# A change to a kernel

A Trainium2 kernel in raw Bass. Each change is traced through the code before it is run; then its result is given, and at the end why.

## The inputs

From the reference program:

~~~python
D_MODEL = 1024
BATCH = 1
SEQ = 256
DEPTH = 1
FOX_HEADS = 8
FOX_HEAD_DIM = 128
FOX_WIDTH = FOX_HEADS * FOX_HEAD_DIM
FOX_BLOCK = 128
GDN_HEADS = 8
GDN_HEAD_K = 128
GDN_HEAD_V = 128
GDN_K_WIDTH = GDN_HEADS * GDN_HEAD_K
GDN_V_WIDTH = GDN_HEADS * GDN_HEAD_V
GDN_CONV = 4
GDN_CONV_CH = 2 * GDN_K_WIDTH + GDN_V_WIDTH
GDN_CHUNK = 64
D_FF = 2816
FFN_CONV = 3
EPS = 1e-6
IN_SIZES = (FOX_WIDTH, FOX_WIDTH, FOX_WIDTH, FOX_HEADS,
            GDN_K_WIDTH, GDN_K_WIDTH, GDN_V_WIDTH, GDN_HEADS, GDN_HEADS, GDN_V_WIDTH,
            D_MODEL, D_MODEL)
D_IN = sum(IN_SIZES)
DEPTH_2 = 4
N_MIXERS = 3
D_FF_2 = 4 * D_MODEL
RMS_EPS = 1e-6
Q_BLOCK = 128
N_BUCKETS = 32
MAX_DISTANCE = 128
N_BIAS_HEADS = 16
A_HEADS = 16
A_HEAD_DIM = 64
IDX_HEADS = 8
IDX_DIM = 64
TOPK_MAX = 256
A_IN = A_HEADS * A_HEAD_DIM + 2 * A_HEAD_DIM + IDX_HEADS * IDX_DIM + IDX_DIM + IDX_HEADS
B_HEADS = 16
B_KV_HEADS = 4
B_HEAD_DIM = 64
WINDOW = 128
C_HEADS = 16
C_Q_RANK = 256
C_KV_RANK = 128
def setup_inputs(seed=0):
    out = dict(first_inputs(seed))
    for name, value in second_inputs(seed + 1).items():
        if name != "x":
            out[name + "_2"] = value
    return out
def setup_inputs(seed=0):
    import zlib
    import numpy as np
    out = dict(_drawn_inputs(seed))
    spreads = {}
    factors = {'a_q_gain_2': 8.0,
     'a_k_gain_2': 8.0,
     'b_q_gain_2': 8.0,
     'b_k_gain_2': 8.0,
     'c_q_a_gain_2': 8.0,
     'c_kv_a_gain_2': 7.903,
     'c_q_gain_2': 8.0,
     'c_k_gain_2': 8.0}
    for name, (base, spread) in spreads.items():
        noise = np.random.default_rng([zlib.crc32(name.encode()), seed]).standard_normal(out[name].shape)
        drawn = base * np.exp(spread * noise) if base else spread * noise
        out[name] = __import__('jax').numpy.asarray(drawn.astype(out[name].dtype))
    for name, factor in factors.items():
        out[name] = (out[name] * factor).astype(out[name].dtype)
    return out
~~~

## The kernel

This version passes the check below. Parts that the changes do not touch are left out, as marked.

~~~python
from contextlib import ExitStack
import numpy as np
import concourse.bass as bass
from concourse import mybir
P = 128
F32 = mybir.dt.float32
F32R = mybir.dt.float32r
I32 = mybir.dt.int32
ALU = mybir.AluOpType
ACT = mybir.ActivationFunctionType
AX = mybir.AxisListType.X
S = 256
NT = S // P
D = 1024
KD = D // P
# ... lines 16 to 18 left out
COLS = 512
# ... lines 20 to 44 left out
def build(nc, x, norm_mix, w_in, fox_f_bias, gdn_conv_w, gdn_a_log, gdn_dt_bias, gdn_norm,
# ... lines 46 to 52 left out
    with ctx:
# ... lines 54 to 58 left out
        def sem(name):
            if name not in sems:
                sems[name] = ctx.enter_context(nc.semaphore("s_" + name))
            return sems[name]
# ... lines 63 to 69 left out
        hTh = hT[:, :, 0, :]
        hTl = hT[:, :, 1, :]
# ... lines 72 to 75 left out
        ident = sb("ident", [P, P])
        tri = sb("tri", [P, P])
        sgt = sb("sgt", [P, P])
# ... lines 79 to 89 left out
        pts_t = sb("pts", [P, 4, 3 * P])
        def slot(n, width=SLOT, off=0):
            return A[:, n * SLOT + off:n * SLOT + off + width]
# ... lines 93 to 95 left out
        def up(t, w=COLS):
            return UP[:, t * COLS:t * COLS + w]
        def acc(n, w=COLS, off=0):
            return AC[:, n * COLS + off:n * COLS + off + w]
        def tpb(n, w=COLS, off=0):
            return TP[:, n * COLS + off:n * COLS + off + w]
        def bank(g, t, w=COLS):
            if g in out_first:
                return acc(2 + t, w)
            return up(t, w) if g % 2 == 0 else acc(t, w)
# ... lines 106 to 152 left out
        items = []
# ... lines 154 to 162 left out
        def two_blocks(view, c0, k_tiles=KD):
# ... lines 164 to 195 left out
        blk_gv = two_blocks(w_in_v, gq0 + 2 * D)
        blk_gqkv = blk_gq + blk_gk + blk_gv
        blk_fqk = two_blocks(w_in_v, fox_q) + two_blocks(w_in_v, fox_k)
# ... lines 199 to 251 left out
        def blk_free(g):
            return sem(f"bank_pair_free_{g % 2}")
# ... lines 254 to 286 left out
        r_tok = small(2)
# ... lines 288 to 300 left out
        fm_blocks = blk_gqkv + blk_fqk
        tk_done = sem("tk_done")
        ft_done = sem("ft_done")
# ... lines 304 to 310 stand in the diff
        feat = lambda n: slot(n).rearrange("p (h s) -> p h s", s=S)
        def a_core():
            def half(h):
# ... lines 314 to 359 left out
        qk_done = sem("qk_pair_done")
# ... lines 361 to 380 left out
        CQ, CK, CV, VP, DA, DT, TI, TT, MISC = 0, 1, 2, 3, 4, 5, 6, 7, 8
        unit = lambda n: slot(n).rearrange("p (u s) -> p u s", s=P)
        GATE = X[:, :, :].rearrange("p t (h e) -> p (t h) e", e=P)
        group = lambda n, g: slot(n)[:, g * COLS:(g + 1) * COLS]
        kdec = slot(MISC, 1024, 1024).rearrange("p (h s) -> p h s", s=P)
# ... lines 386 to 388 left out
        def first_b(g):
            return (Bm if g < 2 else Bm_more)[:, g % 2, :]
        Us = slot(TI).rearrange("p (u s) -> p u s", s=P)
        W = P // 2
# ... lines 393 to 401 stand in the diff
        ge = small(48).rearrange("p (t n) -> p t n", t=NT)
        gu = small(48).rearrange("p (t n) -> p t n", t=NT)
        gl = small(32).rearrange("p (t n) -> p t n", t=NT)
        beta = small(16).rearrange("p (t n) -> p t n", t=NT)
        lf = small(16).rearrange("p (t n) -> p t n", t=NT)
        gg = small(16).rearrange("p (t n) -> p t n", t=NT)
        gc = small(16)
        kd = small(8)
        eg = small(8)
        nbeg = small(8)
        nr = small(32)
# ... lines 413 to 430 left out
        def upto(engine, name, value):
            engine.wait_ge(sem(name), value)
# ... lines 433 to 445 left out
        def ready(engine, n, half=1):
# ... lines 447 to 459 left out
        def evacuated(engine, it):
            g = gid(it)
            engine.wait_ge(blk_free(g), g // 2 + 1)
# ... lines 463 to 465 left out
        def accumulated(engine, it):
            kind, c0 = items[it][0:2]
            engine.wait_ge(spl_free, c0 + (len(items[it][2]) if kind == "block" else 8 * items[it][3]))
        def rms_index(n):
            return rms_order.index(n)
        def gates_exp_act(act, A_):
            upto(act, "g_pre", 1)
# ... lines 473 to 479 stand in the diff
                    t, h = divmod(4 * g + i, H1)
                    last = A_(unit(VP)[:, 4 * g + i, :], tpb(g % 2, P, i * P), ACT.Copy, scale=beta[:, t, h:h + 1])
                last.then_inc(sem("vp_done"), 1)
            upto(act, "gc_done", 1)
            A_(kd, gc[:, 8:16], ACT.Exp)
# ... lines 485 to 513 stand in the diff
            for g in range(2):
                upto(act, "pu_done", g + 1)
                A_(slot(TI, COLS, g * COLS), up(g), ACT.Copy).then_inc(sem("uc_done"), 1)
            beta_v(2)
            for g in range(2):
                upto(act, "ps_done", g + 1)
                A_(slot(CV, COLS, 1024 + g * COLS), acc(g), ACT.Copy).then_inc(sem("sc_done"), 1)
            beta_v(3)
            for g in range(2):
                upto(act, "po_done", g + 1)
                A_(slot(DA, COLS, g * COLS), acc(2 + g), ACT.Copy).then_inc(sem("oc_done"), 1)
# ... lines 525 to 530 left out
            for g in range(2):
                upto(act, "pu_done", 2 + g + 1)
                A_(slot(TI, COLS, (2 + g) * COLS), acc(g), ACT.Copy).then_inc(sem("uc_done"), 1)
# ... lines 534 to 553 left out
        def latent_act(act, A_, b, read_block, ahead, highs):
# ... lines 555 to 560 left out
            act.wait_ge(blk_free(gid(b["lat"])), gid(b["lat"]) // 2 + 1)
# ... lines 562 to 584 left out
            for j in range(4):
# ... lines 586 to 594 left out
                read_block(q[j], lambda t: Q3[:, t * 1536 + j * w:t * 1536 + (j + 1) * w], w, lat_ss[:, 0:2],
                           split_next=False,
# ... lines 597 to 607 left out
        def gates_end_dve(dve, V, link):
            e = ge[:, :, 0:16]
            link(V.scalar_tensor_tensor(e, gu[:, :, 0:16], 1.0, e, ALU.subtract, ALU.subtract))
            upto(dve, "g_ln", 1)
            link(V.reciprocal(gu[:, :, 0:16], gu[:, :, 0:16]))
            link(V.tensor_tensor(e, e, gu[:, :, 0:16], ALU.mult))
            link(V.tensor_tensor(e, gl, e, ALU.subtract))
            V.scalar_tensor_tensor(lf, gx[:, :, 0:8], 0.0, ge[:, :, 0:8], ALU.min, ALU.subtract)
            link(V.scalar_tensor_tensor(gg, gx[:, :, 8:16], 0.0, ge[:, :, 8:16], ALU.max, ALU.add))
            link(V.scalar_tensor_tensor(gg, gg, -1.0, rc_alog.unsqueeze(1).broadcast_to([P, NT, 8]),
                                        ALU.mult, ALU.mult))
            dve.nop().then_inc(sem("g_done"), 1)
# ... lines 620 to 637 stand in the diff
                        last = V.tensor_tensor(dst[part, units(g), :],
# ... lines 639 to 674 stand in the diff
                            V.tensor_tensor(unit(TT)[part, units(g), part], TTc[part, units(g), :], new_t[part],
                                            ALU.subtract)
                        last = V.tensor_tensor(TIc[LOW, units(g), :], TIc[LOW, units(g), :], new_i[LOW], ALU.subtract)
# ... lines 678 to 686 stand in the diff
                for i in range(4):
                    h = 4 * g + i
                    v = unit(VP)[:, H1 + h, :]
                    last = V.scalar_tensor_tensor(v, up(g)[:, i * P:(i + 1) * P], nbeg[:, h:h + 1], v,
                                                  ALU.mult, ALU.add)
                last.then_inc(sem("r1_done"), 1)
            for g in range(2):
                upto(dve, "po_done", 2 + g + 1)
                upto(dve, "qs_done", g + 1)
                V.tensor_tensor(slot(DA, COLS, 1024 + g * COLS), acc(2 + g), hid[:, g * COLS:(g + 1) * COLS],
                                ALU.add).then_inc(sem("o1_done"), 1)
        def fox_scale(dve, V, m):
            dve.wait_ge(ft_done, m + 1)
            V.tensor_scalar(slot((m - 6) // 2, 1024, (m % 2) * 1024), TP[:, :], P ** -0.5 if m < 8 else 1.0,
                            None, ALU.mult).then_inc(fm_done, 1)
# ... lines 702 to 714 left out
        def half_leaves_dve(dve, V, layer, half, t):
# ... lines 716 to 723 left out
            if t == NT - 1:
                last.then_inc(blk_free(gid(it)), 1)
# ... lines 726 to 850 left out
        def latent_dve(dve, V, link, b, ahead, rests):
# ... lines 852 to 890 left out
            def key_norm(j):
# ... lines 892 to 895 left out
                V.tensor_tensor(K3[j][:, :, :, 64:96], ropek.unsqueeze(2).broadcast_to([P, NT, 4, ROPE]),
                                r.broadcast_to([P, NT, 4, ROPE]), ALU.mult).then_inc(sem("k3_ready"), 1)
# ... lines 898 to 909 left out
            for j in range(3):
                query_rope_dve(dve, V, link, q, j)
                query_sums_dve(dve, V, link, q, j)
# ... lines 913 to 921 stand in the diff
            tk_ = lambda v, h, t: v[:, h, t * P:(t + 1) * P]
# ... lines 923 to 986 stand in the diff
                upto(pe, "t_upd", 4 * (level - 1) + g + 1)
                for i in range(4):
                    u = 4 * g + i
                    dst = up(g % 2)[:, i * W:(i + 1) * W]
                    if level < 6:
                        b = Bm[:, g % 2, i * P:(i + 1) * P]
                        for part in (LOW, HIGH):
                            last = M(dst[part, :], b[part, part], TTc[part, u, :], start=True, stop=True)
                    else:
                        last = M(dst[LOW, :], unit(DA)[HIGH, u, LOW], unit(TT)[HIGH, u, HIGH], start=True, stop=True)
                last.then_inc(sem("iu_done"), 1)
# ... lines 998 to 1010 stand in the diff
                        for part in ((LOW, HIGH) if level < 5 else (LOW,)):
                            last = M(new_i[part, :], ut[part, :], TIc[part, u, :], start=True, stop=True)
                last.then_inc(sem("ix_done"), 1)
            for level in range(1, 7):
# ... lines 1015 to 1018 left out
                second_half(level, 1)
                first_half(level, 3)
                second_half(level, 2)
                if level == 1:
# ... lines 1023 to 1028 stand in the diff
                    beta_v_rows(1)
            def heads(dst, lhs, rhs, signal):
                for g in range(2):
                    for i in range(4):
# ... lines 1033 to 1063 left out
        def short_pe(pe, M, transposes, b, block_mm, layer):
            kind, lb = layer % 3, layer // 3
            q0, q1 = b["q"]
            if kind == 0:
# ... lines 1068 to 1071 left out
                def index_scores(pair):
                    for h in (2 * pair, 2 * pair + 1):
                        if h >= 4:
                            upto(pe, "ir_done", 8 * lb + h - 3)
                        part = slice(64 * (h % 2), 64 * (h % 2) + 64)
# ... lines 1077 to 1158 left out
        def _(sp):
# ... lines 1160 to 1190 left out
            for item in items:
# ... lines 1192 to 1205 left out
                else:
                    _, c0, f, n = item
# ... lines 1208 to 1223 left out
        def _(act):
# ... lines 1225 to 1253 left out
            def highs(it, lo, hi):
                for c in list(item_chunks(it))[lo:hi]:
                    high(c)
            def read_block(it, dst, w, scale=None, func=ACT.Copy, square=None, split_next=True):
                if split_next:
                    ahead(it + 1)
                if it in stage_of:
                    scaled(stage_of[it])
                g = gid(it)
                accumulated(act, it)
                if square:
                    for t in range(NT):
                        to, src = square(t)
                        A_(to, src, ACT.Square, scale=scale[:, t:t + 1])
                for t in range(NT):
                    last = A_(dst(t), bank(g, t, w), func, scale=scale[:, t:t + 1])
                last.then_inc(blk_free(g), 1)
# ... lines 1271 to 1286 left out
            def high_half(n, half):
                gain = T_STAGES[n][1]
                act.wait_ge(t_done, 2 * n + half + 1)
                for quarter in range(2):
# ... lines 1291 to 1293 left out
                    else:
                        for k in range(2):
                            last = A_(hTh[:, k0 + k, :], tpb(quarter, S, k * S), ACT.Copy,
                                      scale=gains[:, gain + k0 + k:gain + k0 + k + 1])
# ... lines 1298 to 1319 left out
            def att_core(n, blocks, query_half):
                hb, pb = AH * n, PAIRS * n
                seg = LTS if att_list[n].get("sink") else LT
                for i in range(PAIRS + 3):
# ... lines 1324 to 1338 left out
                    if 2 <= i < PAIRS + 2:
                        if i >= 4:
                            act.wait_ge(ov_done, pb + i - 3)
                        for h in (2 * i - 4, 2 * i - 3):
                            act.wait_ge(tr_done, hb + h + 1)
                            A_(pts_t[:, h % 4, :], tpb(h % 2, 3 * P), ACT.Copy).then_inc(ev_done, 1)
                    if i >= 3:
                        act.wait_ge(ov_done, pb + i - 2)
                        A_(hTh[:, i - 3, :], acc((i - 3) % 2, S), ACT.Copy).then_inc(oh_done, 1)
# ... lines 1348 to 1352 left out
            def ffn(f, it):
# ... lines 1354 to 1359 left out
                def body(j, used, nxt):
# ... lines 1361 to 1382 left out
                    if not nxt:
                        high(dn + 2)
                        high(dn + 3)
                        for half in range(2):
                            act.wait_ge(prod_done, j + (b + 1) + half)
                            A_(uTh[:, half, :], slot(1, S, half * S), ACT.Copy).then_inc(uh_done, 1)
# ... lines 1389 to 1458 left out
            act.dma_start(stage0[0:KD, :], row_src[0][0]).then_inc(sem("mix_in"), 16)
# ... lines 1460 to 1466 left out
            def feature_block(m, split_next=True):
                if m >= 2:
                    act.wait_ge(ft_done, m - 1)
                read_block(fm_blocks[m], lambda t: tk(m)[:, t, :], COLS, r_tok, split_next=split_next)
            def gate_block(j):
                read_block(blk_gz[j], lambda t: X[:, t, j * COLS:(j + 1) * COLS], COLS, r_tok, ACT.Silu,
                           split_next=False)
            def silu(m):
                act.wait_ge(fm_done, m + 1)
                part = slot(m // 2, 1024, (m % 2) * 1024)
                A_(part, part, ACT.Silu).then_inc(silu_done, 1)
# ... lines 1478 to 1498 left out
            A_(small_rows, bank(gid(blk_small), 0, S)[0:24, :], ACT.Copy).then_inc(sem("g_exp"), 1)
# ... lines 1500 to 1504 left out
            last.then_inc(blk_free(gid(blk_small)), 1)
# ... lines 1506 to 1511 left out
            A_(gl, gu[:, :, 0:16], ACT.Ln).then_inc(sem("g_ln"), 1)
            feature_block(4, False)
            upto(act, "angle_done", 1)
# ... lines 1515 to 1521 stand in the diff
                    last = A_(unit(DT)[:, u % 2, :], unit(DA)[:, u, :], ACT.Square, accum_out=oss[:, u:u + 1])
                    if u < 15:
# ... lines 1524 to 1532 stand in the diff
            for j in range(2):
                read_block(blk_gf[j], halves(G_FOX, j), COLS, r_tok, ACT.Sigmoid)
            for j in range(2):
                read_block(blk_gg[j], halves(G_GDN, j), COLS, r_tok, ACT.Sigmoid)
# ... lines 1537 to 1543 left out
            for layer in range(layers):
# ... lines 1545 to 1547 left out
                else:
# ... lines 1549 to 1566 left out
                    def query_half(half):
                        upto(act, "qt_done", 2 * SI[layer] + half + 1)
                        src = TP[:, :] if half == 0 else AC[:, 0:2 * COLS]
                        A_(slot(4, 1024, 1024 * half), src, ACT.Copy, scale=q_gain).then_inc(sem("qc_done"), 1)
                    if kind == 0:
# ... lines 1572 to 1581 left out
                        read_block(b["qi"], lambda t: slot(1, 1024)[:, t * COLS:(t + 1) * COLS], COLS, r_tok,
                                   split_next=False)
# ... lines 1584 to 1586 left out
                        read_block(b["kv"], lambda t: slot(2, 400)[:, t * 200:(t + 1) * 200], 200, r_tok,
                                   split_next=False)
                        upto(act, "kit_ps", 2 * lb + 1)
                        upto(act, "bias_half", lb + 1)
                        A_(slot(3, 1024, 1024), TP[:, :], ACT.Copy).then_inc(sem("qc_done"), 1)
# ... lines 1592 to 1601 left out
                        A_(slot(3, S), acc(2, S), ACT.Copy, scale=gains[:, gk:gk + 1]).then_inc(sem("qc_done"), 1)
# ... lines 1603 to 1633 left out
        def _(pool):
# ... lines 1635 to 1671 left out
            def rms(q):
                pool.wait_ge(ss_done, q + 1)
                link(pool.tensor_scalar(r_tok, ss, 1.0 / D, EPS, ALU.mult, ALU.add))
                pool.tensor_tensor(r_tok, r_tok, mhalf[:, 0:NT], ALU.pow).then_inc(r_done, 1)
# ... lines 1676 to 1680 left out
            def rms_after_final(q):
# ... lines 1682 to 1684 left out
                pool.tensor_tensor(r_tok, r_tok, ss, ALU.mult).then_inc(r_done, 1)
# ... lines 1686 to 1688 left out
            for m in range(4):
                upto(pool, "nr_in", m + 1)
                part = nr[:, 8 * m:8 * m + 8]
                pool.tensor_tensor(part, part, mhalf[:, 0:8], ALU.pow).then_inc(sem("nr_done"), 1)
# ... lines 1693 to 1714 left out
                                       ALU.mult).then_inc(sem("b_done"), 1)
# ... lines 1716 to 1763 left out
                        pool.tensor_scalar(neg_rq[:, 8 * j:8 * j + 8], q_root(j), -att_list[2]["scale"], None, ALU.mult)\
# ... lines 1765 to 1826 left out
        def _(dve):
# ... lines 1828 to 1842 left out
            def rests(it, lo, hi):
                for c in list(item_chunks(it))[lo:hi]:
                    rest(c)
# ... lines 1846 to 1972 left out
            def ffn(f, it):
# ... lines 1974 to 2034 left out
                def body(j, nxt, begin=False):
# ... lines 2036 to 2050 left out
                    V.tensor_tensor(uTl[:, 0:2, :], slot(1, 512).rearrange("p (k s) -> p k s", s=S),
                                    uTh[:, 0:2, :].bitcast(F32), ALU.subtract).then_inc(ul_done, 1)
# ... lines 2053 to 2058 left out
            def ffn_squared(f, it):
# ... lines 2060 to 2074 left out
                def u_low(j, half):
                    dve.wait_ge(uh_done, j * 2 + (ub + half + 1))
                    V.tensor_tensor(uTl[:, 2 * half:2 * half + 2, :],
                                    hid[:, half * COLS:(half + 1) * COLS].rearrange("p (k s) -> p k s", s=S),
                                    uTh[:, 2 * half:2 * half + 2, :].bitcast(F32), ALU.subtract).then_inc(ul_done, 1)
# ... lines 2080 to 2122 left out
            def residual_blocks(blocks, last_signal=None):
                def add(j, it):
# ... lines 2125 to 2129 left out
                    last.then_inc(blk_free(g), 1)
# ... lines 2131 to 2133 left out
            V.tensor_copy(gains[:, 0:KD], up(0, KD)).then_inc(sem("gains_done"), 1)
# ... lines 2135 to 2139 left out
            def conv_tap(m, tap):
                dve.wait_ge(ft_done, m + 1)
                dst = slot(m // 2, 1024, (m % 2) * 1024).rearrange("p (k s) -> p k s", s=S)
                d = 3 - tap
                for k in range(4):
                    w = convw[:, tap * 24 + 4 * m + k:tap * 24 + 4 * m + k + 1]
                    src = TP[:, k * S:(k + 1) * S - d]
                    if tap == 3:
                        last = V.tensor_scalar(dst[:, k, :], src, w, None, ALU.mult)
                    else:
                        last = V.scalar_tensor_tensor(dst[:, k, d:S], src, w, dst[:, k, d:S], ALU.mult, ALU.add)
                if tap:
                    link(last)
                else:
                    last.then_inc(fm_done, 1)
# ... lines 2155 to 2225 left out
            conv_tap(3, 3)
            rests(blk_gv[0], 1, 2)
            conv_tap(3, 2)
            rests(blk_gv[0], 2, 3)
# ... lines 2230 to 2253 stand in the diff
            upto(dve, "gz_done", 1)
            for u in range(16):
# ... lines 2256 to 2262 stand in the diff
            fox_scale(dve, V, 9)
            ahead(blk_fv[1] + 1)
            for it in blk_gf + blk_gg:
                ahead(it + 1)
            fox_core()
            for n, (blocks, gate, gated) in enumerate(((blk_bf, G_FOX, blk_gf), (blk_bg, G_GDN, blk_gg))):
                for j, it in enumerate(blocks):
# ... lines 2270 to 2277 left out
                    last.then_inc(blk_free(g), 1)
# ... lines 2279 to 2289 left out
            for layer in range(layers):
# ... lines 2291 to 2298 left out
                if layer == layers - 1:
                    dve.wait_ge(spl_free, items[it_ffn[layer + 1]][1] + 8 * it_n[layer + 1] - 2)
# ... lines 2301 to 2305 left out
        def _(pe):
# ... lines 2307 to 2309 left out
            def use(c, it, outs, lh, ll, k0, first, last, part=None):
                ch = chunks[c]
                if part is None:
                    part = range(ch.nk)
                if part[0] == 0:
                    pe.wait_ge(split_done, c + 1 if it is None else it * 8 + (c + 1 - 8))
                w_hi = wh[:, c % SPL, 0:size(c)].rearrange("p (k n) -> p k n", k=ch.nk)
                w_lo = wl[:, c % SPL, 0:size(c)].rearrange("p (k n) -> p k n", k=ch.nk)
                for k in part:
                    if second_half[0] is not None and lh is hTh and (k0 + k) % 2 == 0:
                        pe.wait_ge(t_split, second_half[0] + (k0 + k) // 2 + 1)
                        if k0 + k == KD - 2:
                            second_half[0] = None
                    if att_wait[0] is not None:
                        pe.wait_ge(att_wait[0][0], att_wait[0][1] + k0 + k + 1)
                        if k0 + k == KD - 1:
                            att_wait[0] = None
                    a_hi = [lh[:, k0 + k, t * P:(t + 1) * P] for t in range(NT)]
                    a_lo = [ll[:, k0 + k, t * P:(t + 1) * P] for t in range(NT)]
                    for t in range(NT):
                        M(outs[t], a_hi[t], w_hi[:, k, :], start=first and k == 0, stop=False)
                    for t in range(NT):
                        M(outs[t], a_hi[t], w_lo[:, k, :], start=False, stop=False)
                    for t in range(NT):
                        ins = M(outs[t], a_lo[t], w_hi[:, k, :], start=False, stop=last and k == ch.nk - 1)
                if part[-1] == ch.nk - 1:
                    ins.then_inc(spl_free, 1)
# ... lines 2337 to 2366 left out
            def begin_block(it, k):
                _, c0, cs_, g = items[it]
                if k == 0 and g >= 2:
                    pe.wait_ge(blk_free(g), g // 2)
# ... lines 2371 to 2374 left out
            def block_mm(it, lh=hTh, ll=hTl, k_first=0, tail=None, within=None):
                n = stage_of.get(it)
                if n is not None:
                    if n in whole:
                        stage_half(n, 0)
                        if n == t_in1:
                            upto(pe, "mix_in", 16)
                            transposes([(up(0, KD), stage0[0:KD, :])], sem("gt_done"))
                            upto(pe, "gains_done", 1)
                    hidden(n)
                _, c0, cs_, g = items[it]
                ahead_k = begun.get(it, 0)
                if g >= 2 and not ahead_k:
                    pe.wait_ge(blk_free(g), g // 2)
# ... lines 2389 to 2402 left out
            def transposes(pairs, signal):
                for dst, src in pairs:
                    k = src.shape[0]
                    last = pe.transpose(dst, src, ident[0:k, 0:k])
                last.then_inc(signal, 1)
# ... lines 2408 to 2417 left out
            def fox_core(blocks_of):
                for i in range(H1 // 2 + 3):
# ... lines 2420 to 2422 left out
                    if i < H1 // 2:
                        for h in (2 * i, 2 * i + 1):
# ... lines 2425 to 2432 left out
                            for (t, kt), terms in gates.items():
                                part = dst[:, (t + kt) * P:(t + kt + 1) * P]
# ... lines 2435 to 2453 left out
            def att_core(n):
# ... lines 2455 to 2457 left out
                def scores(p):
# ... lines 2459 to 2471 left out
                    last.then_inc(qk_done, 1)
# ... lines 2473 to 2586 left out
            def feature_transpose(m):
                evacuated(pe, fm_blocks[m])
                if m >= 1:
                    pe.wait_ge(fm_done, m)
                transposes([(TP[:, k * S + t * P:k * S + (t + 1) * P], tk(m)[:, t, k * P:(k + 1) * P])
                            for k in range(4) for t in range(NT)], ft_done)
# ... lines 2593 to 2603 left out
            def small_columns_mm():
                _, c0, _, g = items[blk_small]
                pe.wait_ge(blk_free(g), g // 2)
# ... lines 2607 to 2633 left out
            transposes([(acc(2, n_gain_rows - KD), stage1[0:n_gain_rows - KD, :])], sem("gt_done"))
# ... lines 2635 to 2638 left out
            small_columns_mm()
            block_mm(blk_gv[0], within=small_columns_back)
            norm_sums(3)
# ... lines 2642 to 2657 stand in the diff
            for it in blk_gf + blk_gg:
                block_mm(it)
            pe.wait_ge(fm_done, 10)
# ... lines 2661 to 2696 left out
~~~

## The check

Each version is built for the chip and then run in the instruction-level simulator with its race detector on. The run must end, and the outputs must be finite and agree with the reference within bounds. A version can fail by a data race, a semaphore race, a deadlock, NaN or inf, wrong values, a read of memory that it has not written, or a refusal by the build. The simulator fills memory that was never written with NaN and refuses most reads of bytes that still belong to an earlier tile. The race detector takes semaphore waits and drains, with what follows from them, as order. Queue order serves between TensorE's matmuls and transposes, except in the row-tile case below; on another engine it does not order a compute instruction's write after an earlier compute instruction's read, whatever the distance. It also counts as data races, when nothing orders them, two engines on one PSUM bank and 32-partition quadrant, reads included; two matmuls from different row tiles of one tiling mode into one bank and quadrant; and two Pool instructions in which different Q7 cores both read or both write the same 16 partitions, the cores being counted from each operand's start partition. A wait on an engine's compute instruction covers its earlier compute instructions. Most reads of SBUF or PSUM bytes last written under another tensor's name are refused, padding included.

## Change 1, to the kernel above

~~~diff
--- before.py
+++ after.py
@@ -304,7 +304,8 @@
         fm_done = sem("fm_done")
         silu_done = sem("silu_done")
         def tk(m):
-            home = slot(3, 1024) if m == 5 else slot(6, 1024, (m % 2) * 1024)
+            parked = pts_t[:, :, :].rearrange("p b n -> p (b n)")[:, 0:1024]
+            home = parked if m == 6 else slot(3, 1024) if m == 5 else slot(6, 1024, (m % 2) * 1024)
             return home.rearrange("p (t n) -> p t n", t=NT)
         cores = []
         QF, KF, VF = 0, 1, 2
@@ -393,9 +394,12 @@
         LOW, HIGH = slice(0, W), slice(W, P)
         TIc = slot(TI, 1024).rearrange("p (u s) -> p u s", s=W)
         TTc = slot(TI, 1024, 1024).rearrange("p (u s) -> p u s", s=W)
+        both_inverses = slot(TI).rearrange("p (a n) -> p a n", a=2)
         units = lambda g: slice(4 * g, 4 * g + 4)
-        def quarter(bank):
-            return bank[:, 0:4 * W].rearrange("p (u s) -> p u s", s=W)
+        def straight_part(g):
+            return acc(g % 2, 4 * W).rearrange("p (u s) -> p u s", s=W)
+        def turned_part(g):
+            return acc(g % 2, 4 * W, 4 * W).rearrange("p (u s) -> p u s", s=W)
         UTs = hid[:, :].rearrange("p (b n) -> p b n", b=2)
         small_rows = hid[0:24, 0:S]
         gx = small(48).rearrange("p (t n) -> p t n", t=NT)
@@ -473,7 +477,7 @@
             A_(ge[:, :, 0:16], ge[:, :, 0:16], ACT.Exp, scale=-1.0)
             A_(rc_alog, rc_alog, ACT.Exp)
             A_(ge[:, :, 16:24], gx[:, :, 16:24], ACT.Exp, scale=-1.0).then_inc(sem("g_exp"), 1)
-        def delta_rule_act(act, A_, silu):
+        def delta_rule_act(act, A_, silu, park, next_high):
             def beta_v(g):
                 upto(act, "vt_done", g + 1)
                 for i in range(4):
@@ -485,29 +489,34 @@
             A_(eg, gc[:, 0:8], ACT.Exp).then_inc(sem("g_eg"), 1)
             for g in range(4):
                 upto(act, "rr_done", g + 1)
-                A_(group(DA, g), acc(2 * (g % 2)), ACT.Exp)
-                A_(group(DT, g), acc(2 * (g % 2) + 1), ACT.Exp).then_inc(sem("de_done"), 1)
+                A_(group(DA, g), acc(2), ACT.Exp)
+                A_(group(DT, g), acc(3), ACT.Exp).then_inc(sem("de_done"), 1)
                 upto(act, "de_done", 2 * g + 1)
                 for u in range(4 * g, 4 * g + 4):
                     t, h = divmod(u, H1)
                     v = unit(DA)[:, u, :]
                     last = A_(v, v, ACT.Copy, scale=beta[:, t, h:h + 1])
                 last.then_inc(sem("de_done"), 1)
+            park()
             silu(4)
             upto(act, "bias_out", 16)
             act.wait_ge(sem("g_eg"), 1)
-            for g in range(2):
+            def decayed_keys(g):
                 upto(act, "kt_done", g + 1)
                 for i in range(4):
                     h = 4 * g + i
-                    last = A_(kdec[:, h, :], up(g)[:, i * P:(i + 1) * P], ACT.Copy, scale=kd[:, h:h + 1])
+                    last = A_(kdec[:, h, :], acc(2 + g)[:, i * P:(i + 1) * P], ACT.Copy, scale=kd[:, h:h + 1])
                 last.then_inc(sem("kc_done"), 1)
             for level in range(1, 7):
                 part = slice(0, P) if level < 6 else LOW
                 for g in range(4):
                     upto(act, "iu_done", 4 * (level - 1) + g + 1)
                     A_(UTs[part, g % 2, 0:4 * W], up(g % 2)[part, 0:4 * W], ACT.Copy).then_inc(sem("iuc_done"), 1)
-                    if level == 4 and g == 0:
+                    if level in (2, 3) and g in (1, 3):
+                        next_high(2 * (level - 2) + g // 2)
+                    if level == 4 and g < 2:
+                        decayed_keys(g)
+                    if level == 4 and g == 2:
                         silu(5)
                 if level >= 5:
                     beta_v(level - 5)
@@ -620,18 +629,19 @@
         def norm_sums_dve(dve, V, m):
             upto(dve, "nr_ps", m + 1)
             V.tensor_scalar(nr[:, 8 * m:8 * m + 8], acc(3).rearrange("p (n e) -> p n e", e=64)[:, :, 0], EPS, None, ALU.add).then_inc(sem("nr_in"), 1)
-        def delta_rule_dve(dve, V, link, conv_tap):
-            def normalise(n):
-                upto(dve, "rb_done", n + 1)
-                which = CQ if n < 4 else CK
-                part = slot(which, COLS, (n % 4) * COLS)
-                V.scalar_tensor_tensor(part, part, P ** -0.5 if n < 4 else 1.0, up(n % 2), ALU.mult, ALU.mult)                 .then_inc(sem("nn_done"), 1)
+        def delta_rule_dve(dve, V, link, conv_tap, rests):
             def attention_product(g):
                 upto(dve, "qk_done", g + 1)
-                V.tensor_tensor(group(DT, g), acc(g), group(DT, g), ALU.mult).then_inc(sem("at_done"), 1)
+                V.tensor_tensor(group(DT, g), acc(2 + g % 2), group(DT, g), ALU.mult).then_inc(sem("at_done"), 1)
+            def next_low(c):
+                rests(blk_fqk[1], c, c + 1)
+            def decayed_products(g):
+                upto(dve, "kk_done", g + 1)
+                upto(dve, "de_done", 2 * g + 2)
+                V.tensor_tensor(group(DA, g), up(g % 2), group(DA, g), ALU.mult).then_inc(sem("aa_done"), 1)
             def first_inverse(g):
                 upto(dve, "bt_done", g + 1)
-                turned = (up if g < 2 else tpb)(g % 2).rearrange("p (u s) -> p u s", s=P)
+                turned = (up(g) if g < 2 else acc(g)).rearrange("p (u s) -> p u s", s=P)
                 straight = first_b(g).rearrange("p (u s) -> p u s", s=P)
                 for dst, src in ((TTc, turned), (TIc, straight)):
                     for part in (LOW, HIGH):
@@ -639,36 +649,24 @@
                                                ident[part, part].unsqueeze(1).broadcast_to([W, 4, W]),
                                                src[part, :, part], ALU.subtract)
                 last.then_inc(sem("t_upd"), 1)
-            normalise(0)
-            normalise(1)
+            decayed_products(0)
+            decayed_products(1)
             conv_tap(4, 1)
-            normalise(2)
-            normalise(3)
-            conv_tap(4, 0)
             upto(dve, "g_eg", 1)
             link(V.scalar_tensor_tensor(nbeg, eg, -1.0, beta[:, 1, :], ALU.mult, ALU.mult))
-            for n in range(4, 8):
-                normalise(n)
+            decayed_products(2)
+            conv_tap(4, 0)
+            decayed_products(3)
             for g in range(4):
-                upto(dve, "kk_done", g + 1)
-                upto(dve, "de_done", 2 * g + 2)
-                V.tensor_tensor(group(DA, g), acc(g), group(DA, g), ALU.mult).then_inc(sem("aa_done"), 1)
-            first_inverse(0)
-            first_inverse(1)
-            attention_product(0)
-            attention_product(1)
-            first_inverse(2)
-            first_inverse(3)
-            attention_product(2)
-            attention_product(3)
+                first_inverse(g)
             for level in range(1, 7):
                 for g in range(4):
                     upto(dve, "ix_done", 4 * (level - 1) + g + 1)
                     upto(dve, "t_upd", 4 * level - 3 + g)
-                    new_t, new_i = quarter(acc(2 * (g % 2))), quarter(acc(2 * (g % 2) + 1))
+                    new_t, new_i = turned_part(g), straight_part(g)
                     if level < 5:
-                        V.tensor_tensor(TTc[:, units(g), :], TTc[:, units(g), :], new_t, ALU.subtract)
-                        last = V.tensor_tensor(TIc[:, units(g), :], TIc[:, units(g), :], new_i, ALU.subtract)
+                        pair = both_inverses[:, :, 4 * W * g:4 * W * (g + 1)]
+                        last = V.tensor_tensor(pair, pair, acc(g % 2).rearrange("p (a n) -> p a n", a=2), ALU.subtract)
                     elif level == 5:
                         upto(dve, "tz_done", 1)
                         for part in (HIGH, LOW):
@@ -678,9 +676,13 @@
                     else:
                         last = V.tensor_scalar(unit(TT)[LOW, units(g), HIGH], new_t[LOW], -1.0, None, ALU.mult)
                     last.then_inc(sem("t_upd"), 1)
-                    tap = {(1, 3): 3, (2, 1): 2, (2, 3): 1, (3, 1): 0}.get((level, g))
+                    tap = {(1, 3): 3, (2, 2): 2, (2, 3): 1, (3, 2): 0}.get((level, g))
                     if tap is not None:
                         conv_tap(5, tap)
+                    if level in (2, 3) and g < 2:
+                        attention_product(2 * (level - 2) + g)
+                    if level in (2, 3) and g in (1, 3):
+                        next_low(2 * (level - 2) + g // 2)
             for g in range(2):
                 upto(dve, "pp_done", g + 1)
                 upto(dve, "vp_done", 2 + g + 1)
@@ -913,9 +915,20 @@
         def gate_sums_pe(pe, M):
             upto(pe, "g_done", 1)
             upto(pe, "gains_done", 2)
-            M(acc(2, 8), tri[:, :], gg[:, 1, :], start=True, stop=True)
-            M(acc(2, 8, 8), sgt[:, :], gg[:, 0, :], start=True, stop=True).then_inc(sem("gc_ps"), 1)
-        def delta_rule_pe(pe, M, transposes, feature_transpose):
+            M(up(0, 8), tri[:, :], gg[:, 1, :], start=True, stop=True)
+            M(up(0)[:, 8:16], sgt[:, :], gg[:, 0, :], start=True, stop=True).then_inc(sem("gc_ps"), 1)
+        def norm_rows_pe(pe, n):
+            upto(pe, "nr_done", n // 2 + 1)
+            if n == 1:
+                upto(pe, "nr_in", 4)
+            if n >= 2:
+                upto(pe, "nn_done", n - 1)
+            for i in range(4):
+                col = 4 * n + i
+                last = pe.transpose(acc(2 + n % 2)[:, i * P:(i + 1) * P], nr[:, col:col + 1].broadcast_to([P, P]),
+                                    ident[:, :])
+            last.then_inc(sem("rb_done"), 1)
+        def delta_rule_pe(pe, M, transposes, feature_transpose, dense):
             cq = slot(CQ).rearrange("p (h s) -> p h s", s=S)
             ck = slot(CK).rearrange("p (h s) -> p h s", s=S)
             cv = slot(CV).rearrange("p (h s) -> p h s", s=S)
@@ -923,64 +936,71 @@
             uh = lambda u: (u // H1, u % H1)
             def decay(g):
                 upto(pe, "gs_done", g + 1)
-                if g >= 2:
-                    upto(pe, "de_done", 2 * g - 3)
+                if g == 0:
+                    upto(pe, "nn_done", 8)
+                else:
+                    upto(pe, "de_done", 2 * g - 1)
                 for i in range(4):
                     behind = hid[:, (g % 2) * COLS + i * P:(g % 2) * COLS + (i + 1) * P]
-                    M(acc(2 * (g % 2), P, i * P), tri[:, :], behind, start=True, stop=True)
-                    last = M(acc(2 * (g % 2) + 1, P, i * P), behind, tri[:, :], start=True, stop=True)
+                    M(acc(2, P, i * P), tri[:, :], behind, start=True, stop=True)
+                    last = M(acc(3, P, i * P), behind, tri[:, :], start=True, stop=True)
                 last.then_inc(sem("rr_done"), 1)
-            def norm_rows(n):
-                if n >= 2:
-                    upto(pe, "nn_done", n - 1)
+            def key_products(g):
+                if g == 0:
+                    upto(pe, "gc_done", 1)
+                if g >= 2:
+                    upto(pe, "aa_done", g - 1)
                 for i in range(4):
-                    col = 4 * n + i
-                    last = pe.transpose(up(n % 2)[:, i * P:(i + 1) * P], nr[:, col:col + 1].broadcast_to([P, P]),
-                                        ident[:, :])
-                last.then_inc(sem("rb_done"), 1)
+                    t, h = uh(4 * g + i)
+                    last = M(up(g % 2)[:, i * P:(i + 1) * P], tk_(ck, h, t), tk_(ck, h, t), start=True, stop=True)
+                last.then_inc(sem("kk_done"), 1)
+            def query_products(g):
+                if g < 2:
+                    upto(pe, "t_upd", g + 3)
+                else:
+                    upto(pe, "at_done", g - 1)
+                for i in range(4):
+                    t, h = uh(4 * g + i)
+                    last = M(acc(2 + g % 2, P, i * P), tk_(ck, h, t), tk_(cq, h, t), start=True, stop=True)
+                last.then_inc(sem("qk_done"), 1)
+            def first_transposes(g):
+                upto(pe, "b_done", g + 1)
+                if g < 2:
+                    upto(pe, "aa_done", g + 3)
+                else:
+                    upto(pe, "de_done", 7)
+                transposes([((up(g) if g < 2 else acc(g))[:, i * P:(i + 1) * P], first_b(g)[:, i * P:(i + 1) * P])
+                            for i in range(4)], sem("bt_done"))
+            def key_transposes(g):
+                upto(pe, "at_done", g + 3)
+                transposes([(acc(2 + g, P, i * P), tk_(ck, 4 * g + i, 0)) for i in range(4)], sem("kt_done"))
             def beta_v_rows(g):
                 if g >= 2:
                     upto(pe, "vp_done", g - 1)
                 transposes([(tpb(g % 2, P, i * P), tk_(cv, uh(4 * g + i)[1], uh(4 * g + i)[0])) for i in range(4)],
                            sem("vt_done"))
-            evacuated(pe, blk_gv[0])
+            dense(0)
+            dense(1)
+            evacuated(pe, blk_gv[1])
+            gate_sums_pe(pe, M)
             decay(0)
-            upto(pe, "gc_done", 1)
-            upto(pe, "nr_in", 4)
+            key_products(1)
+            key_products(0)
+            dense(2)
             decay(1)
-            evacuated(pe, blk_gv[1])
-            upto(pe, "nr_done", 4)
-            norm_rows(0)
-            norm_rows(1)
+            dense(3)
+            key_products(2)
+            key_products(3)
             decay(2)
-            norm_rows(2)
+            dense(4)
+            first_transposes(0)
             decay(3)
-            for n in range(3, 8):
-                norm_rows(n)
-            upto(pe, "nn_done", 8)
-            upto(pe, "de_done", 8)
-            for g in range(4):
-                for i in range(4):
-                    t, h = uh(4 * g + i)
-                    last = M(acc(g, P, i * P), tk_(ck, h, t), tk_(ck, h, t), start=True, stop=True)
-                last.then_inc(sem("kk_done"), 1)
-            for g in range(2):
-                transposes([(up(g)[:, i * P:(i + 1) * P], tk_(ck, 4 * g + i, 0)) for i in range(4)], sem("kt_done"))
-            for g0 in (0, 2):
-                for g in (g0, g0 + 1):
-                    upto(pe, "aa_done", g + 1)
-                    for i in range(4):
-                        t, h = uh(4 * g + i)
-                        last = M(acc(g, P, i * P), tk_(ck, h, t), tk_(cq, h, t), start=True, stop=True)
-                    last.then_inc(sem("qk_done"), 1)
-                for g in (g0, g0 + 1):
-                    upto(pe, "b_done", g + 1)
-                    if g < 2:
-                        upto(pe, "kc_done", g + 1)
-                    else:
-                        pe.wait_ge(fm_done, 5)
-                    transposes([((up if g < 2 else tpb)(g % 2)[:, i * P:(i + 1) * P], first_b(g)[:, i * P:(i + 1) * P])
-                                for i in range(4)], sem("bt_done"))
+            dense(5)
+            first_transposes(1)
+            dense(6)
+            first_transposes(2)
+            first_transposes(3)
+            dense(7)
             def first_half(level, g):
                 if level < 6:
                     upto(pe, "b_done", 4 * level + g + 1)
@@ -998,13 +1018,13 @@
             def second_half(level, g):
                 upto(pe, "iuc_done", 4 * (level - 1) + g + 1)
                 if level == 1 and g < 2:
-                    upto(pe, "at_done", 2 * g + 2)
+                    evacuated(pe, blk_fqk[0])
                 else:
                     upto(pe, "t_upd", 4 * level + g - 1)
                 for i in range(4):
                     u = 4 * g + i
                     ut = UTs[:, g % 2, i * W:(i + 1) * W]
-                    new_t, new_i = acc(2 * (g % 2), W, i * W), acc(2 * (g % 2) + 1, W, i * W)
+                    new_t, new_i = acc(g % 2, W, (4 + i) * W), acc(g % 2, W, i * W)
                     for part in ((LOW, HIGH) if level < 6 else (LOW,)):
                         last = M(new_t[part, :], TIc[part, u, :], ut[part, :], start=True, stop=True)
                     if level < 6:
@@ -1023,6 +1043,12 @@
                     upto(pe, "t_upd", 4)
                     feature_transpose(5)
                 second_half(level, 3)
+                if level in (1, 2):
+                    query_products(2 * level - 2)
+                    query_products(2 * level - 1)
+                if level == 3:
+                    key_transposes(0)
+                    key_transposes(1)
                 if level == 4:
                     pe.wait_ge(silu_done, 6)
                     beta_v_rows(0)
@@ -1515,7 +1541,9 @@
             A_(cs, cs, ACT.Sin).then_inc(sem("cs_done"), 1)
             highs(blk_fqk[0], 0, 4)
             feature_block(5, False)
-            delta_rule_act(act, A_, silu)
+            delta_rule_act(act, A_, silu,
+                           lambda: read_block(fm_blocks[6], lambda t: tk(6)[:, t, :], COLS, r_tok, split_next=False),
+                           lambda c: highs(blk_fqk[1], c, c + 1))
             upto(act, "o1_done", 2)
             for c in range(4):
                 for u in range(4 * c, 4 * c + 4):
@@ -1524,9 +1552,9 @@
                         link(last)
                 if c == 3:
                     last.then_inc(sem("oss_done"), 1)
-                highs(blk_fqk[1], c, c + 1)
-            feature_block(6, False)
-            for m in range(7, 10):
+                highs(blk_fqk[2], c, c + 1)
+            feature_block(7, False)
+            for m in range(8, 10):
                 feature_block(m)
             for j in range(2):
                 read_block(blk_fv[j], halves(VF, j), COLS, r_tok)
@@ -2230,24 +2258,39 @@
             conv_tap(3, 1)
             rests(blk_gv[0], 3, 4)
             conv_tap(3, 0)
+            def normalise(n):
+                upto(dve, "rb_done", n + 1)
+                which = CQ if n < 4 else CK
+                part = slot(which, COLS, (n % 4) * COLS)
+                V.scalar_tensor_tensor(part, part, P ** -0.5 if n < 4 else 1.0, acc(2 + n % 2), ALU.mult, ALU.mult)\
+                 .then_inc(sem("nn_done"), 1)
             norm_sums_dve(dve, V, 2)
             rests(blk_gv[1], 0, 1)
             gates_start_dve(dve, V, link)
-            rests(blk_gv[1], 1, 3)
+            norm_sums_dve(dve, V, 3)
+            rests(blk_gv[1], 1, 2)
+            normalise(0)
+            normalise(1)
+            rests(blk_gv[1], 2, 3)
             gates_middle_dve(dve, V)
             rests(blk_gv[1], 3, 4)
+            normalise(2)
+            normalise(3)
+            gates_end_dve(dve, V, link)
             rests(blk_fqk[0], 0, 1)
-            norm_sums_dve(dve, V, 3)
-            gates_end_dve(dve, V, link)
+            conv_tap(4, 3)
+            normalise(4)
+            normalise(5)
             rests(blk_fqk[0], 1, 2)
-            conv_tap(4, 3)
+            normalise(6)
+            normalise(7)
             rests(blk_fqk[0], 2, 3)
+            conv_tap(4, 2)
             upto(dve, "gc_ps", 1)
-            V.tensor_copy(gc, acc(2, 16)).then_inc(sem("gc_done"), 1)
-            conv_tap(4, 2)
+            V.tensor_copy(gc, up(0, 16)).then_inc(sem("gc_done"), 1)
             rests(blk_fqk[0], 3, 4)
-            delta_rule_dve(dve, V, link, conv_tap)
-            rests(blk_fqk[1], 0, 4)
+            delta_rule_dve(dve, V, link, conv_tap, rests)
+            rests(blk_fqk[2], 0, 4)
             upto(dve, "ro_done", 1)
             upto(dve, "gz_done", 1)
             for u in range(16):            upto(dve, "ro_done", 1)
@@ -2256,7 +2299,8 @@
                 v = unit(DA)[:, u, :]
                 last = V.scalar_tensor_tensor(v, v, oss[:, u:u + 1], GATE[:, u, :], ALU.mult, ALU.mult)
             last.then_inc(t_ready, 1)
-            for m in range(7, 10):
+            fox_scale(dve, V, 6)
+            for m in range(8, 10):
                 ahead(fm_blocks[m] + 1)
                 fox_scale(dve, V, m - 1)
             ahead(blk_fv[0] + 1)
@@ -2642,16 +2686,21 @@
             def inside_gv1(i):
                 if i == 1:
                     feature_transpose(4)
-                if i == 2:
-                    gate_sums_pe(pe, M)
+                norm_rows_pe(pe, 2 * i)
+                norm_rows_pe(pe, 2 * i + 1)
+            def first_query_block(k):
+                _, c0, _, g = items[blk_fqk[0]]
+                if k == 0:
+                    pe.wait_ge(blk_free(g), g // 2)
+                use(c0 + k // 2, None, [bank(g, t) for t in range(NT)], hTh, hTl, k - k % 2, k == 0, k == KD - 1,
+                    range(k % 2, k % 2 + 1))
             block_mm(blk_gv[1], within=inside_gv1)
-            delta_rule_pe(pe, M, transposes, feature_transpose)
-            upto(pe, "o1_done", 2)
-            for m in range(6, 10):            upto(pe, "o1_done", 2)
-            for m in range(6, 10):
+            delta_rule_pe(pe, M, transposes, feature_transpose, first_query_block)
+            for m in range(7, 10):
                 block_mm(fm_blocks[m])
-                if m >= 7:
-                    feature_transpose(m - 1)
+                if m == 7:
+                    upto(pe, "o1_done", 2)
+                feature_transpose(m - 1)
             block_mm(blk_fv[0])
             feature_transpose(9)
             block_mm(blk_fv[1])
~~~

### Trace

1. The hunks in diff order.
- `tk(m)`: m == 6 moves to the first 1024 columns of `pts_t`.
- Views: `both_inverses` over slot TI. `straight_part`/`turned_part` share one bank, `acc(g % 2)`, columns 0:256 and 256:512.
- `delta_rule_act`: decay exps read `acc(2)` and `acc(3)`. It adds `park()`, `next_high` and `decayed_keys(g)`, which reads `acc(2 + g)` at level 4.
- `delta_rule_dve`: `normalise` leaves. `decayed_products(g)` reads `up(g % 2)`. `attention_product` reads `acc(2 + g % 2)`, and moves to levels 2 and 3. Both inverses are updated in one instruction for levels 1 to 4.
- `gate_sums_pe`: writes `up(0)`. New `norm_rows_pe` writes `acc(2 + n % 2)`.
- `delta_rule_pe`: new `decay`, `key_products`, `query_products`, `first_transposes`, `key_transposes`, and a `dense(k)` weave.
- `second_half`: waits for `blk_fqk[0]` evacuated at level 1. Query products and key transposes go to the ends of levels 1 to 3.
- ACT main: parks block 6, shifts the highs to `blk_fqk[2]`, resumes at `feature_block(7)`.
- DVE main: `normalise(0..7)` is woven among rests and gates. `gc` is copied from `up(0, 16)`. `fox_scale` 6 is taken early.
- PE main: norm rows inside `blk_gv[1]`, `first_query_block`, block loop from 7.

2. Which banks does the woven block take? `bank` gives `up(t)` for even g and `acc(t)` for odd g, apart from the g in `out_first`. The old code waited `evacuated(pe, blk_gv[0])` before using `acc(0)`, and `evacuated(pe, blk_gv[1])` before `up`. So `blk_gv[1]` lies in `up` and the next block, `blk_fqk[0]`, in `acc(0)`, `acc(1)`. The item order itself is left out. Decay, norm rows and `first_transposes(2)`, `(3)` use `acc(2)`, `acc(3)`; key products use `up`. No start flag lands in `acc(0)` or `acc(1)` between `dense(0)` and `dense(7)`, so the open sums keep their bits.

3. Does `dense(k)` select the right tiles? k = 0: chunk c0, k0 = 0, part range(0,1), `start=first and k == 0` true, and it waits `split_done`. k = 1: same chunk, k0 + k = 1, no start, `part[-1] == ch.nk - 1` with two tiles per chunk, so `spl_free` rises. k = 5: chunk c0 + 2, k0 = 4, tile 5. k = 7: chunk c0 + 3, k0 = 6, tile 7, stop true. The four `spl_free` increments agree with four chunks. This is consistent.

4. Norm rows. n = 0 waits `nr_done` 1; n = 1 also waits `nr_in` 4, which covers the read of `acc(3)` by `norm_sums_dve(3)`. n = 4 waits `nn_done` 3, so `normalise(2)` has read `acc(2)`. n = 7 waits `nn_done` 6, the read of `acc(3)` by `normalise(5)`. If `within` is called for i = 0..3, all eight rows come. Those lines are left out, as is the reader of the gain rows in `acc(2)`, which the old `gate_sums_pe` guarded with `gains_done` 2. Neither is decided here.

5. Can the weave lock before delta starts? DVE `normalise(4)` and `(5)` need PE i = 2. That needs `nn_done` 4 from `normalise(3)`, earlier on DVE. `normalise(6)` and `(7)` need i = 3, which needs `nn_done` 6. `gc_ps` then needs only dense(0), dense(1), the evacuation of `blk_gv[1]` and `g_done`, all issued without needing `gc_done`. No cycle shows in the printed lines.

6. Next the start of `delta_rule_pe`, as issued on TensorE:
 - `gate_sums_pe` writes `up(0)` columns 0:16, `gc_ps` = 1.
 - `decay(0)` writes `acc(2)`, `acc(3)`, `rr_done` = 1.
 - `key_products(1)`: neither `if g == 0` nor `if g >= 2` applies; it writes `up(1)`, `last.then_inc(sem("kk_done"), 1)`, so `kk_done` = 1.
 - `key_products(0)`: waits `gc_done` 1, writes `up(0)`, `kk_done` = 2.
 The group order is 1, 0, then 2, 3.

7. What does the consumer require? `decayed_products(0)` does `upto(dve, "kk_done", g + 1)`, that is 1, and `upto(dve, "de_done", 2 * g + 2)`, that is 2. It then reads `up(g % 2)` = `up(0)`. The value 1 is reached by `key_products(1)`, the writer of `up(1)`. The four matmuls into `up(0)` come after that increment.

8. Does another edge cover those matmuls? `de_done` 2 comes from ACT after `rr_done` 1, which `decay(0)` raises before either key product. `gc_done` runs from DVE to PE, so it only puts the copy of `gc` before the matmuls. The preceding `rests(blk_fqk[0], 3, 4)` depends on highs of ACT and on ring slots freed by older chunks, not on `key_products(0)`. `upto` is a plain `wait_ge`. Nothing orders the PE write of `up(0)` before the DVE read, and both touch the same bank in all quadrants. The Trainium skill's PSUM page says two engines at once on one bank and quadrant raise a collision, and asks for a semaphore guard per bank. The race exists by ordering whatever the timing.

9. Group 1 and later: `decayed_products(1)` waits `kk_done` 2, which covers both earlier products. Group 2 waits 3, raised by `key_products(2)` after its `aa_done` 1 wait; group 3 waits 4. Only group 0 is uncovered. All increments come from PE in order, so the semaphore itself is not raced.

10. The remaining places, briefly. `decay(1)` waits `de_done` 1, after both exps of group 0; `decay(3)` waits 5. `first_transposes(0)` waits `aa_done` 3, the last read of `up(0)`; groups 2 and 3 wait `de_done` 7, the last exps from `acc(2)`, `acc(3)`. `query_products(0)` waits `t_upd` 3, `(1)` waits 4, and `(2)` waits `at_done` 1. `key_transposes(0)` waits `at_done` 3. These cover their banks.

11. Level updates: `both_inverses` has TIc first and TTc at 1024; the bank has straight at 0:256 and turned at 256:512, so the halves match. `second_half(1, 0)` waits for the evacuation of `blk_fqk[0]`, supplied by `park()` after `dense(7)`. `park()` writes `pts_t`, whose printed ACT writer belongs to the later attention. No fault closes out of these.

12. Weighing: the certain fault is the `kk_done` wait of group 0, satisfied by the product of group 1 while `up(0)` is still to be written. It stands on every schedule and comes before the level loop. Wrong values could follow, but the detector should name the unordered PE write and DVE read of `up(0)` first. The forecast is a data race.

Verdict before the run: it fails with a data race (chance of passing: 4 in 100).

### Result

The version failed with a data race.

~~~text
PsumBankConflict: PSUM bank conflict (core 0): DVE READ(p_UP) and the earlier PE WRITE(p_UP) both use PSUM bank 0, partitions 0-31, and nothing orders them: the earlier instruction is PE instruction #566 and engine DVE is only synchronized with PE instructions through #562.
Prior Instruction I-7279 :  PE Matmult out=[dt.float32@p_UP_set+384:[[1024, 128], [1, 128]]] in=[dt.float32@t_A_set+2816:[[18432, 128], [1, 128]], dt.float32@t_A_set+2816:[[18432, 128], [1, 128]]] start_tensor_calc=True stop_tensor_calc=True tile_size=(128, 128) tile_position=(0, 0)  update:S[s_kk_done]++1
Current Instruction I-4213 : DVE TensorTensor wait:S[s_de_done]>=2 out=[dt.float32@t_A_set+8192:[[18432, 128], [1, 512]]] in=[dt.float32@p_UP_set:[[1024, 128], [1, 512]], dt.float32@t_A_set+8192:[[18432, 128], [1, 512]]] op=AluOpType.mult  update:S[s_aa_done]++1
~~~

## Trying a fix

Steps 7 and 8 found this. `s_kk_done` reaches 1 with PE #562, the last matmul of `key_products(1)`; #566, writing `p_UP_set+384`, ends `key_products(0)` at count 2. `decayed_products(0)` must wait for 2. Raising that wait keeps the early start of group 1 while `gc` is copied.

~~~diff
--- before.py
+++ after.py
@@ -637,5 +637,5 @@
                 rests(blk_fqk[1], c, c + 1)
             def decayed_products(g):
-                upto(dve, "kk_done", g + 1)
+                upto(dve, "kk_done", max(g + 1, 2))
                 upto(dve, "de_done", 2 * g + 2)
                 V.tensor_tensor(group(DA, g), up(g % 2), group(DA, g), ALU.mult).then_inc(sem("aa_done"), 1)
~~~

Count 2 comes after the four matmuls into `up(0)`, so the DVE read is ordered; groups 1 to 3 keep 2, 3 and 4. No cycle arises: `key_products(0)` needs only `gc_done`, raised earlier on DVE, and of the key products it is `key_products(2)`, issued later, that first needs `aa_done` 1. The remaining risk is a second fault behind this one, in the later bank moves, the parked block or waits on left-out lines. The printed waits there look complete. Chance of passing: 82 in 100.

The patched version passed the check.

The patched version passed, which confirms the wait at group 0; it was not run on a chip. The patch cures the fault. It adds no spare order, because count 2 is raised by `key_products(0)` itself, the writer of `up(0)`. It gives up nothing of the change: group 1's product is still issued before the `gc_done` wait. No other printed place needed mending.

## Why change 1 failed

A count says how many groups are done, not which. The rule follows from the code, where both calls raise one semaphore, and from the message. Before the change `for g in range(4)` issued the products in index order, each into its own `acc(g)`, so the wait for `g + 1` always named the bank being read.

A chip can be harmed too: DVE may read before the matmuls land, and the Trainium skill's PSUM page says a TensorE write meeting a VectorE read in one bank and quadrant raises a collision and mostly gives the reader wrong data. How often the timing would meet it is not run.

The trace in hindsight. The forecast was right, by the true cause. Steps 6 to 8 decided it. Recounted: `nn_done` 3 for n = 4 and 6 for n = 7, `de_done` 1 and 5 for `decay(1)` and `decay(3)`, `aa_done` 3, `at_done` 1 and 3 all agree with the code. Step 5 says that `gc_ps` needs only four things, but `gate_sums_pe` also waits for `gains_done` 2, whose second increment is on lines left out. Steps 2 and 4 rested partly on left-out lines, the item order, the `within` calls and the reader of the gain rows, and said so. The patched version, which differs only in one wait value, passed, which settles those doubts for the check. No second fault showed.

To carry over. When producer calls that share one counting semaphore are issued out of index order, find the count that the writer of the bank being read actually raises, and check that the consumer waits for at least that count. A wait that a later compute instruction of the same engine meets also serves for its earlier compute, as count 2 does for `up(1)`.
